# A change to a kernel

A Trainium2 kernel in raw Bass. Each change is traced through the code before it is run; then its result is given, and at the end why.

## The inputs

From the reference program:

~~~python
D_MODEL = 1024
BATCH = 1
SEQ = 512
DEPTH = 2
DEC_BATCH = 8
DEC_SEQ = 16
PAST_LEN = 256
CHUNK = 64
Q_BLOCK = 128
EPS = 1e-6
GLA_HEADS = 4
GLA_DK = 64
GLA_DV = 128
GLA_GATE_RANK = 16
GLA_GATE_NORM = 16.0
MLA_HEADS = 8
MLA_Q_LORA = 384
MLA_KV_LORA = 256
MLA_NOPE = 64
MLA_ROPE = 32
MLA_V = 64
MLA_SCALE = 1.0 / math.sqrt(MLA_NOPE + MLA_ROPE)
ROPE_BASE = 10000.0
MIX_WIDTH = GLA_HEADS * GLA_DV + MLA_HEADS * MLA_V
D_FF = 2816
N_MOD = 9
SPLITS = (GLA_HEADS * GLA_DK, GLA_HEADS * GLA_DK, GLA_HEADS * GLA_DV, GLA_GATE_RANK,
          GLA_HEADS * GLA_DV, MLA_Q_LORA, MLA_KV_LORA, MLA_ROPE)
IN_COLS = GLA_HEADS * (2 * GLA_DK + 2 * GLA_DV) + GLA_GATE_RANK + MLA_Q_LORA + MLA_KV_LORA + MLA_ROPE
kernel_name = 'hymba_gla_mla_macaron_stream'
_drawn_inputs = setup_inputs
def setup_inputs(seed: int = 0) -> dict:
    key = jax.random.key(seed)
    ks = jax.random.split(key, 24)
    def nrm(k, shape, scale=1.0):
        return jax.random.normal(k, shape, jnp.float32) * scale
    return {
        'x_prompt': nrm(ks[0], (BATCH, SEQ, D_MODEL)),
        'x_sample': nrm(ks[1], (DEC_BATCH, DEC_SEQ, D_MODEL)),
        'cache_ckv': nrm(ks[2], (DEPTH, DEC_BATCH, PAST_LEN, MLA_KV_LORA)),
        'cache_kpe': nrm(ks[3], (DEPTH, DEC_BATCH, PAST_LEN, MLA_ROPE)),
        'state_gla': nrm(ks[4], (DEPTH, DEC_BATCH, GLA_HEADS, GLA_DK, GLA_DV), 0.5),
        'c_prompt': nrm(ks[5], (BATCH, D_MODEL)),
        'c_sample': nrm(ks[6], (DEC_BATCH, D_MODEL)),
        'ln_g': 1.0 + nrm(ks[7], (DEPTH, 3, D_MODEL), 0.02),
        'w_ada': nrm(ks[8], (DEPTH, D_MODEL, N_MOD * D_MODEL), 0.3 * D_MODEL ** -0.5),
        'b_ada': nrm(ks[9], (DEPTH, N_MOD * D_MODEL), 0.01),
        'w_ffn1_in': nrm(ks[10], (DEPTH, D_MODEL, 2 * D_FF), D_MODEL ** -0.5),
        'w_ffn1_out': nrm(ks[11], (DEPTH, D_FF, D_MODEL), D_FF ** -0.5),
        'w_ffn2_in': nrm(ks[12], (DEPTH, D_MODEL, 2 * D_FF), D_MODEL ** -0.5),
        'w_ffn2_out': nrm(ks[13], (DEPTH, D_FF, D_MODEL), D_FF ** -0.5),
        'w_in': nrm(ks[14], (DEPTH, D_MODEL, IN_COLS), D_MODEL ** -0.5),
        'w_gk2': nrm(ks[15], (DEPTH, GLA_GATE_RANK, GLA_HEADS * GLA_DK), GLA_GATE_RANK ** -0.5),
        'b_gk2': nrm(ks[16], (DEPTH, GLA_HEADS * GLA_DK), 0.01),
        'gla_norm_g': 1.0 + nrm(ks[17], (DEPTH, GLA_DV), 0.02),
        'mla_qnorm_g': 1.0 + nrm(ks[18], (DEPTH, MLA_Q_LORA), 0.02),
        'w_uq': nrm(ks[19], (DEPTH, MLA_Q_LORA, MLA_HEADS * (MLA_NOPE + MLA_ROPE)), MLA_Q_LORA ** -0.5),
        'mla_kvnorm_g': 1.0 + nrm(ks[20], (DEPTH, MLA_KV_LORA), 0.02),
        'w_ukv': nrm(ks[21], (DEPTH, MLA_KV_LORA, MLA_HEADS * (MLA_NOPE + MLA_V)), MLA_KV_LORA ** -0.5),
        'w_out': nrm(ks[22], (DEPTH, MIX_WIDTH, D_MODEL), MIX_WIDTH ** -0.5),
        'final_g': 1.0 + nrm(ks[23], (D_MODEL,), 0.02),
    }
def setup_inputs(seed=0):
    import zlib
    import numpy as np
    out = dict(_drawn_inputs(seed))
    spreads = {}
    factors = {'b_gk2': 8.0,
     'gla_norm_g': 4.926,
     'mla_qnorm_g': 8.0,
     'mla_kvnorm_g': 2.942,
     'final_g': 2.895}
    for name, (base, spread) in spreads.items():
        noise = np.random.default_rng([zlib.crc32(name.encode()), seed]).standard_normal(out[name].shape)
        drawn = base * np.exp(spread * noise) if base else spread * noise
        out[name] = jnp.asarray(drawn.astype(out[name].dtype))
    for name, factor in factors.items():
        out[name] = (out[name] * factor).astype(out[name].dtype)
    return out
~~~

## The kernel

This version passes the check below. Parts that the changes do not touch are left out, as marked.

~~~python
from contextlib import ExitStack
import concourse.bass as bass
from concourse import mybir
F32 = mybir.dt.float32
F32R = mybir.dt.float32r
ALU = mybir.AluOpType
ACT = mybir.ActivationFunctionType
AX = mybir.AxisListType
P = 128
D = 1024
DC = D // P
SEQ, NDEC, DSEQ, PAST = 512, 8, 16, 256
NT = SEQ + NDEC * DSEQ
HALF = NT // 2
HP1 = SEQ - HALF
NS = 1 + NDEC
DEPTH = 2
NFF = 22
PORT = (8, 8, 6)
PBASE = (0, 8, 16)
FFN_U = 2 * NFF + 3 * DC
MIX_U = 32
MIX_T = DC
OUT_T = 6 * DC + MIX_T
LAYER_U = 2 * FFN_U + MIX_U
# ... lines 26 to 33 left out
CH, SUB = 64, 16
NCH, NSUB = SEQ // CH, CH // SUB
GH, GK, GV, GR = 4, 64, 128, 16
MH, NOPE, ROPE, MV = 8, 64, 32, 64
QL, KL = 3, 2
# ... lines 39 to 44 left out
U_S, U_GQ, U_GK, U_GOG, U_GV, U_CQ, U_CKV, U_UQ, U_UK, U_UV, U_OUT = 0, 1, 3, 5, 9, 13, 16, 18, 22, 23, 24
class Signal:
    def __init__(self, sem, per_layer):
        self.sem, self.per_layer, self.sent = sem, per_layer, 0
    def send(self, ins):
        ins.then_inc(self.sem, 1)
        self.sent += 1
    def wait(self, eng, l, k):
        assert 0 <= k < self.per_layer
        eng.wait_ge(self.sem, l * self.per_layer + (k + 1))
    def last(self, eng, l):
        self.wait(eng, l, self.sent - 1)
def build(nc, xT, cT, lng, bada, fing, selc, wmain, wada, scanm, gk2_in, gains_in, tri_in, bd_in, seqm_in,
          ident_in, mrow_in, cs_in, ukT, wuv_in, past_kT, past_v, past_pe, s0_in,
          y_out, ckv_out, kpe_out, glap_out, glas_out):
    with ExitStack() as ctx:
# ... lines 61 to 73 left out
        bank = [ctx.enter_context(nc.psum_tensor(f"bank{i}", [P, 512], F32)) for i in range(8)]
# ... lines 75 to 101 left out
        gain = new("gain", [P, 8])
# ... lines 103 to 141 left out
        cq = in_a("cq", [P, QL, NT], 0)
        ckv = in_a("ckv", [P, KL, NT], 8192)
        gq = in_a("gq", [P, 2, NT], 15360)
        gk = in_a("gk", [P, 2, NT], 20480)
        gb = in_a("gb", [P, 2, NT], 25600)
        gog = in_a("gog", [P, GH, NT], 30720)
# ... lines 148 to 155 left out
        v_g = in_b("v_g", [P, 5, GH * GV], 0)
# ... lines 157 to 159 left out
        kd_t = in_b("kd_t", [P, 4, 2, P], 25600)
# ... lines 161 to 169 left out
        kg = in_b("kg", [P, NT], 52736)
        q_h = in_b("q_h", [96, MH, NT], 0)
        k_h = in_b("k_h", [96, MH, SEQ], 20480)
# ... lines 173 to 176 left out
        c_hi = in_n("c_hi", [P, KL, NT], 0, 0, F32R)
        c_lo = in_n("c_lo", [P, KL, NT], 1, 0, F32R)
        o_sq = in_n("o_sq", [P, 2 * NT], 0, 2)
        o_rs = in_n("o_rs", [P, 2 * NT], 1, 2)
        qn_hi = in_n("qn_hi", [P, QL, NT], 0, 4, F32R)
        qn_lo = in_n("qn_lo", [P, QL, NT], 1, 4, F32R)
# ... lines 183 to 188 left out
        o_hi = in_n("o_hi", [P, DC, NT], 0, 0, F32R)
        o_lo = in_n("o_lo", [P, DC, NT], 1, 0, F32R)
# ... lines 191 to 193 left out
        wslot_free = sem("wslot_free")
# ... lines 195 to 232 left out
        def signal(name, per_layer):
            signals.append(Signal(sem(name), per_layer))
            return signals[-1]
        cst_in = sem("cst_in")
        proj_mm = signal("proj_mm", 14)
        z_mm = signal("z_mm", 4)
        gv_mm = signal("gv_mm", 4)
# ... lines 240 to 243 left out
        kdt_mm = signal("kdt_mm", 4)
        ds_mm = signal("ds_mm", 8)
# ... lines 246 to 248 left out
        k_mm = signal("k_mm", 3)
# ... lines 250 to 256 left out
        gqk_out = signal("gqk_out", 8)
# ... lines 258 to 261 left out
        lsq = signal("lsq", 5)
        lrs = signal("lrs", 8)
        kdt_out = signal("kdt_out", 4)
# ... lines 265 to 271 stand in the diff
        pt_out = signal("pt_out", 40)
        chi_out = signal("chi_out", 5)
        ohi_out = signal("ohi_out", 9)
        s_out = signal("s_out", 2)
        z_out = signal("z_out", 4)
        gv_out = signal("gv_out", 5)
        ckv_ev = signal("ckv_ev", 4)
# ... lines 279 to 283 left out
        qk_ready = signal("qk_ready", 8)
        zeroed = signal("zeroed", 1)
# ... lines 286 to 288 left out
        gla_fin = signal("gla_fin", 6)
        lat_n = signal("lat_n", 10)
        clo = signal("clo", 5)
        rope_done = signal("rope_done", 16)
        kpe_done = signal("kpe_done", 2)
# ... lines 294 to 299 left out
        olo = signal("olo", 9)
        scan_in, cs_ld, uk_in, uv_in, kv_st, gla_st, s_in = (
            sem(n) for n in ("scan_in", "cs_ld", "uk_in", "uv_in", "kv_st", "gla_st", "s_in"))
# ... lines 303 to 314 left out
        GLA_BANKS = (dict(A=4, AS=5, KT=0, KTS=(7, 0), DS=(1, 2), DSS=(3, 6), O=(4, 5, 7), ST=(1, 2, 3)),
# ... lines 316 to 320 left out
        cols = (slice(0, HALF), slice(HALF, NT))
# ... lines 322 to 372 left out
        def _(pool):
# ... lines 374 to 377 left out
            def norm_samples(g, wait_x):
                sv = us[:].rearrange("p m (i t) -> p m i t", t=DSEQ)
# ... lines 380 to 404 left out
        def _(act):
# ... lines 406 to 419 left out
            def last_squares(g, at):
                act.wait_ge(acc_done, 8 * g + DC - 3)
                for s in range(2):
# ... lines 423 to 428 left out
                    act.activation(sq[(DC - 1) % 2][:, cols[s]], x[:, DC - 1, cols[s]], ACT.Square).then_inc(sq_done, 1)
# ... lines 430 to 436 left out
            def norm_hi(g):
                for k in range(2 * DC):
# ... lines 439 to 442 left out
                    if k == DC:
                        act.wait_ge(us_step, 3 * g + 3)
                        act.copy(n_hi[:, :, SEQ:NT], us[:]).then_inc(nhi_s_done, 1)
            def ffn(l, f):
                for p in range(3):
# ... lines 448 to 451 left out
                    with act.Fori(0, PORT[p] // 2) as i:
                        for q in range(2):
                            if f == 0 and q == 0:
                                ada_in(i, 0)
                            for s in range(2):
                                hp = half_pair(l, f, p, 2 * i + q, s)
                                if s == 0:
                                    act.wait_ge(gate_done, pair(l, f, p, 2 * i + q) + 1)
                                else:
                                    act.wait_ge(wslot_free, unit(l, f, p, 0) + 4 * i + 2 * q + 6)
                                act.wait_ge(gate_free, hp + 1)
                                act.activation(sil[s][:], bank[2 * s][:, 0:HALF], ACT.Silu).then_inc(sil_done, 1)
# ... lines 464 to 478 left out
            def mix_act(l):
                def feed(k):
                    split_hi(l * LAYER_U + FFN_U + k + LEAD, l * (LAYER_U // 2) + (FFN_U + k + LEAD) // 2, k % 4)
                def tile_done(s, n, k):
                    if s == 0:
                        proj_mm.wait(act, l, n)
                    else:
                        act.wait_ge(wslot_free, l * LAYER_U + FFN_U + k + 5)
                def exp_decay(dst, src):
                    e_done.send(act.activation(dst, src, ACT.Exp, scale=1.0 / GATE_NORM))
# ... lines 489 to 495 stand in the diff
                def key_exps(j):
                    dec.wait(act, l, 3 * j + 1)
                    exp_decay(k_sub[:], k_sub[:])
                    dec.wait(act, l, 3 * j + 2)
                    exp_decay(k_dec[:], k_dec[:])
# ... lines 501 to 503 left out
                act.dma_start(w_gk[:], gk2_in[bass.ds(l, 1)].rearrange("l r c -> (l r) c")).then_inc(scan_in, 16)
                act.dma_start(s_s[:], s0_in[bass.ds(2 * l, 1)].rearrange("l p i v -> (l p) i v")).then_inc(s_in, 16)
# ... lines 506 to 540 left out
                act.wait_ge(wslot_free, l * LAYER_U + FFN_U + U_CKV + 1 + 5)
                for c in range(QL + KL):
                    if c < QL:
                        cq_out.wait(act, l, 5)
                        src = cq[:, c, :]
                    else:
                        ckv_ev.wait(act, l, 3)
                        src = ckv[:, c - QL, :]
# ... lines 549 to 553 left out
                for i in range(4):
                    b = bank[(1, 2, 3, 6)[i]][:, 0:HALF]
                    lat_mm.wait(act, l, i)
                    lrs.send(act.activation(b, b, ACT.Ln, bias=eps[:, 0:1], scale=1.0 / ((QL if i < 2 else KL) * P)))
                for i in range(4):
# ... lines 559 to 564 stand in the diff
                    lat_n.wait(act, l, 2 * c + 1)
                    chi_out.send(act.copy(qn_hi[:, c, :], cq[:, c, :]))
                for c in range(KL):
                    lat_n.wait(act, l, 6 + 2 * c + 1)
                    chi_out.send(act.copy(c_hi[:, c, :], ckv[:, c, :]))
                clo.wait(act, l, 2)
                act.dma_start(uk_t[:], ukT[bass.ds(l, 1)].rearrange("l r h c -> (l r) h c")).then_inc(uk_in, 16)
                lat_n.wait(act, l, 9)
# ... lines 573 to 589 stand in the diff
                            gla_fin.wait(act, l, i)
                        osq.send(act.activation(o_sq[:, c0:c1], bank[g["O"][i]][:, 0:c1 - c0], ACT.Square))
# ... lines 592 to 609 left out
                qk_ready.wait(act, l, 7)
                ds_mm.wait(act, l, 7)
                kdt_mm.wait(act, l, 3)
                att_mm.wait(act, l, 3)
                act.dma_start(cs[:], cs_in).then_inc(cs_ld, 16)
                for h in range(MH):
# ... lines 616 to 618 left out
                    for s in range(2):
                        if h % 2 and s:
                            act.wait_ge(wslot_free, l * LAYER_U + FFN_U + U_UQ + h // 2 + 5)
                        else:
                            q_mm.wait(act, l, 3 * (h // 2) + 2 * (h % 2) + s)
# ... lines 624 to 648 stand in the diff
                        s_mm.wait(act, l, i - NPB)
                    at = l * NDEC + i
                    for dst, src in ((pk_t[n][:], past_kT[bass.ds(at, 1)].rearrange("a p c n -> (a p) c n")),
                                     (pp_t[n][NOPE:96, :], past_pe[bass.ds(at, 1)].rearrange("a p n -> (a p) n"))):
                        act.dma_start(dst, src).then_inc(keys_in[n], 16)
                def load_values(i):
# ... lines 655 to 657 left out
                    act.dma_start(pv[n][:], past_v[bass.ds(l * NDEC + i, 1)].rearrange("a p c n -> (a p) c n"))\
                        .then_inc(vals_in[n], 16)
                act.wait_ge(gla_st, 64 * l + 64)
# ... lines 661 to 676 stand in the diff
                        n, b = it % 4, bank[SBANKS[it % 4]]
                        p_max.wait(act, l, it)
# ... lines 679 to 696 left out
                    if 2 <= it < 42:
# ... lines 698 to 704 left out
                        else:
                            qt = (jt - NDEC) % 4
                            if jt >= NDEC + 3:
                                pv_mm.wait(act, l, jt - NDEC - 3)
                            pt_out.send(act.copy(pt_p[jt % 3][:, 0:qt + 1, :],
                                                 b[:, 0:P * (qt + 1)].rearrange("p (c t) -> p c t", t=P)))
                    if NPB <= it + 4 < NDEC:
                        load_keys(it + 4)
                    if NPB <= it + 1 < NDEC:
                        load_values(it + 1)
                    if it == NDEC + 7:
                        uv_mm.wait(act, l, 0)
                        ohi_out.send(act.copy(o_hi[:, 4:8, SEQ:NT], bank[1][:, :].rearrange("p (c t) -> p c t", t=P)))
                    hp = (it - 5 - NDEC - 7) // 8
                    if it == NDEC + 8 * hp + 12 and 0 <= hp < 4:
                        pv_mm.wait(act, l, 8 * hp + 7)
# ... lines 721 to 755 left out
        def _(pe):
            pe.sem_inc(wslot_free, 4)
# ... lines 758 to 787 left out
            def ffn(l, f):
                g = 3 * l + 2 * f
                for p in range(3):
# ... lines 791 to 822 left out
                    for m in range(DC):
                        slot = (2 * PORT[p] + m) % 4
                        pe.wait_ge(wlo_done, unit(l, f, p, 2 * PORT[p] + m) + 1)
                        for s in range(2):
# ... lines 827 to 834 left out
                            mm.then_inc(wslot_free if s else out_done, 1)
            def mix_pe(l):
                def unit_in(k):
                    pe.wait_ge(wlo_done, l * LAYER_U + FFN_U + k + 1)
                def tile(k, n, chunks, first, r_hi, r_lo, banks, waits, s0):
                    slot = k % 4
                    for s in range(2):
# ... lines 842 to 846 left out
                        if s == 1 and first + chunks == n:
                            mm.then_inc(wslot_free, 1)
                        else:
                            s0.send(mm)
                def proj(k, banks, waits):
                    unit_in(k)
                    tile(k, DC, DC, 0, n_hi, n_lo, banks, waits, proj_mm)
# ... lines 854 to 856 left out
                for s in range(2):
                    for c in range(DC):
                        tokens_in(3 * l + 1, s, c)
                        for k in (U_S, U_GQ):
                            mm = mm3(bank[2 * k + s][:, 0:HALF], k % 4, c, n_hi[:, c, cols[s]], n_lo[:, c, cols[s]],
                                     c == 0, c == DC - 1)
                            if c == DC - 1:
                                mm.then_inc(wslot_free, 1) if s else proj_mm.send(mm)
# ... lines 865 to 877 left out
                for q in range(4):
                    unit_in(U_GV + q)
                    slot = (U_GV + q) % 4
                    for t in range(5):
# ... lines 882 to 893 left out
                        if t == 4:
                            mm.then_inc(wslot_free, 1)
# ... lines 896 to 899 left out
                proj(U_CQ + 2, (5, 0), (((gv_out, 1),), ((gv_out, 2),)))
                proj(U_CKV, (1, 2), (((gv_out, 3),), ((gv_out, 4),)))
                proj(U_CKV + 1, (3, 6), (((cq_out, 0),), ((cq_out, 1),)))
# ... lines 903 to 909 stand in the diff
                    else:
                        kdt_out.wait(pe, l, 1)
                        ds_out.wait(pe, l, 3)
                    for n in range(NCH):
                        for i in range(NSUB):
                            ln = SUB * (i + 1)
                            at = NCH * SUB * i * (i + 1) // 2 + n * ln
                            r0, c0 = CH * (n % 2), (n // 2) * P + i * SUB
                            dst = bank[b["A"]][r0:r0 + ln, :].rearrange("p (n h t) -> p n h t", n=4, h=2)[
                                :, n // 2, :, i * SUB:(i + 1) * SUB]
                            t0 = n * CH + i * SUB
                            mm = pe.matmul(dst, k_sub[:, at:at + ln], q_sub[:, :, t0:t0 + SUB], start=True, stop=True)
                    att_mm.send(mm)
                    att_mm.send(pe.matmul(bank[b["AS"]][:, 0:2 * P], k_sub[:, KHAT[NSUB]:KHAT[NSUB] + P],
# ... lines 924 to 930 stand in the diff
                        orn.wait(pe, l, 0)
                    for t in range(4):
                        mm = pe.transpose(bank[b["KT"]][:, t * P:(t + 1) * P], k_dec[:, t * P:(t + 1) * P], ident[:])
                    kdt_mm.send(mm)
                    k, o = b["KTS"]
                    if j:
                        o_mul.wait(pe, l, 0)
                    kdt_mm.send(pe.transpose(bank[k][:, o:o + P], k_dec[:, SEQ:NT], ident[:]))
                def gla_states(j):
                    b = GLA_BANKS[j]
                    kdt_out.wait(pe, l, 2 * j + 1)
# ... lines 942 to 948 stand in the diff
                            for hh in range(2):
                                h = 2 * j + hh
                                mm = pe.matmul(bank[b["DS"][q]][GK * hh:GK * hh + GK, (n % 4) * GV:(n % 4 + 1) * GV],
                                               kd_t[:, n // 2, n % 2, GK * hh:GK * hh + GK],
                                               v_g[:, n // 2, h * GV:(h + 1) * GV], start=True, stop=True)
                        ds_mm.send(mm)
                    kds_out.wait(pe, l, j)
                    for q in range(2):
                        if j == 0:
                            lat_n.wait(pe, l, 9)
                        elif q == 1:
                            o_mul.wait(pe, l, 0)
                        for i in range(4 * q, 4 * q + 4):
                            for hh in range(2):
                                h = 2 * j + hh
                                mm = pe.matmul(bank[b["DSS"][q]][GK * hh:GK * hh + GK, (i % 4) * GV:(i % 4 + 1) * GV],
                                               kd_s[:, i, GK * hh:GK * hh + GK], v_g[:, 4, h * GV:(h + 1) * GV],
                                               start=True, stop=True)
# ... lines 967 to 973 stand in the diff
                        if j:
                            o_mul.wait(pe, l, 1 + q)
# ... lines 976 to 1004 left out
                def gla_stats(j):
                    b = GLA_BANKS[j]
                    for i, (c0, c1) in enumerate(OSPAN):
                        osq.wait(pe, l, 3 * j + i)
                        if j == 0:
                            ds_out.wait(pe, l, (0, 1, 2)[i])
                        else:
                            ds_out.wait(pe, l, (4, 5, 5)[i])
                            att_out.wait(pe, l, 3)
# ... lines 1014 to 1019 stand in the diff
                        ckv_ev.wait(pe, l, 3)
                    first, last, b0 = (c == 0, c == QL - 1, (1, 2)) if c < QL else (c == QL, c == QL + KL - 1, (3, 6))
                    for s in range(2):
                        mm = pe.matmul(bank[b0[s]][:, 0:HALF], ones[:], lat_sq[c % 2][:, cols[s]], start=first, stop=last)
                        if last:
# ... lines 1025 to 1036 stand in the diff
                        unit_in(k)
                    if h == 0:
                        clo.wait(pe, l, 2)
# ... lines 1040 to 1045 left out
                    tile(k, 6, QL, 3 * (h % 2), qn_hi, qn_lo, QBANKS[h], waits, q_mm)
                unit_in(U_UK)
                clo.wait(pe, l, 4)
                for hp in range(4):
# ... lines 1050 to 1055 left out
                    mm.then_inc(wslot_free, 1) if hp == 3 else k_mm.send(mm)
                unit_in(U_UV)
                slot = U_UV % 4
                for t in range(4):
# ... lines 1060 to 1070 left out
                    mm.then_inc(wslot_free, 1) if t == 3 else v_mm.send(mm)
# ... lines 1072 to 1076 left out
                for n in range(4):
                    kh_out.wait(pe, l, 2 * n + 1)
# ... lines 1079 to 1083 left out
                def scores(it):
# ... lines 1085 to 1091 left out
                    if it < NDEC:
# ... lines 1093 to 1104 left out
                        pe.matmul(b[:, 0:PAST], q, pp_t[n][NOPE:96, :], start=False, stop=True, skip_group_check=True)
                        s_mm.send(pe.matmul(b[:, PAST:PAST + DSEQ], q, kg[NOPE:96, new], start=False, stop=True,
                                            skip_group_check=True))
# ... lines 1108 to 1114 stand in the diff
                        s_mm.send(pe.matmul(b[:, w - CH:w], mrow[0:1, 0:P], mrow[0:1, P:P + CH], start=False, stop=True,
                                            skip_group_check=True))
                def transposes(it):
# ... lines 1118 to 1123 left out
                    src, n = (p_s[it % 4], 3) if it < NDEC else (p_p[it % 4], (it - NDEC) % 4 + 1)
# ... lines 1125 to 1127 left out
                def values(it):
# ... lines 1129 to 1146 left out
                    hp, r0 = h // 2, MV * (h % 2)
# ... lines 1148 to 1171 left out
                for m in range(DC):
                    unit_in(U_OUT + m)
                    if m == 0:
                        olo.wait(pe, l, 8)
                        p_exp.wait(pe, l, 39)
                    for s in range(2):
# ... lines 1178 to 1183 left out
                        mm.then_inc(wslot_free if s else out_done, 1)
# ... lines 1185 to 1208 left out
        def _(dve):
# ... lines 1210 to 1236 left out
            def norm_apply(l, k, ready):
# ... lines 1238 to 1245 left out
                def lo(k):
# ... lines 1247 to 1295 left out
            def ffn(l, f):
                for p in range(3):
                    with dve.Fori(0, PORT[p] // 2) as i:
                        t = DEPTH * ADA_PRO + l * ADA_IN + PBASE[p] // 2 + i
                        for q in range(2):
# ... lines 1301 to 1303 left out
                            for s in range(2):
                                if f == 0 and q == 1 and s == 1:
                                    ada_evict(t)
                                hp = half_pair(l, f, p, 2 * i + q, s)
# ... lines 1308 to 1311 left out
                                dve.wait_ge(gate_free, hp + 3)
                                hid = bass.ds(2 * i + q, 1)
                                dve.tensor_copy(h_hi[:, hid, cols[s]], hf[s][:].unsqueeze(1)).then_inc(hhi_done, 1)
                                dve.wait_ge(hhi_done, hp + 1)
# ... lines 1316 to 1333 left out
            def mix_dve(l):
# ... lines 1335 to 1337 left out
                def used(k):
                    dve.wait_ge(wslot_free, l * LAYER_U + FFN_U + k + 5)
# ... lines 1340 to 1347 left out
                for s in range(2):
                    if s == 0:
                        proj_mm.wait(dve, l, 0)
# ... lines 1351 to 1368 left out
                def decays_in(j):
                    b = gb[:, j, :]
                    if j:
                        kdt_mm.wait(dve, l, 1)
                        att_mm.wait(dve, l, 1)
                    v = b.rearrange("p (n t) -> p n t", t=SUB)
                    ref = v[:, :, SUB // 2 - 1:SUB // 2]
                    dec.send(dve.tensor_tensor(k_dec[:].rearrange("p (n t) -> p n t", t=SUB), v,
                                               ref.broadcast_to((P, NT // SUB, SUB)), ALU.subtract))
                    blk = b[:, 0:SEQ].rearrange("p (n t) -> p n t", t=CH)
                    for i in range(NSUB):
                        ln, r = SUB * (i + 1), SUB * i + SUB // 2 - 1
                        dst = k_sub[:, KHAT[i]:KHAT[i + 1]].rearrange("p (n t) -> p n t", t=ln)
                        dve.tensor_tensor(dst, blk[:, :, r:r + 1].broadcast_to((P, NCH, ln)), blk[:, :, 0:ln],
                                          ALU.subtract)
                    sv = b[:, SEQ:NT].rearrange("p (n t) -> p n t", t=DSEQ)
# ... lines 1385 to 1394 stand in the diff
                        o_mm.wait(dve, l, 2)
                    dve.tensor_copy(elast[:, 0:NCH].unsqueeze(2),
                                    e_b[:, 0:SEQ].rearrange("p (n t) -> p n t", t=CH)[:, :, CH - 1:CH])
                    dve.tensor_copy(elast[:, NCH:NCH + NDEC].unsqueeze(2),
                                    e_b[:, SEQ:NT].rearrange("p (n t) -> p n t", t=DSEQ)[:, :, DSEQ - 1:DSEQ])
# ... lines 1400 to 1405 stand in the diff
                    qk_ready.last(dve, l)
                    dve.tensor_tensor(k_dec[:, 0:SEQ].rearrange("p (n t) -> p n t", t=CH),
# ... lines 1408 to 1412 left out
                    for i in range(NSUB):
                        ln = SUB * (i + 1)
                        dst = k_sub[:, KHAT[i]:KHAT[i + 1]].rearrange("p (n t) -> p n t", t=ln)
                        dve.tensor_tensor(dst, dst, kb[:, :, 0:ln], ALU.mult)
                    dst = k_sub[:, KHAT[NSUB]:KHAT[NSUB] + P]
# ... lines 1418 to 1456 stand in the diff
                    if j:
                        o_mm.wait(dve, l, 2)
                    src = bank[b["A"]][:, :].rearrange("p (n h t) -> p n h t", n=4, h=2)
                    for par in range(2):
                        for i in range(NSUB):
                            r = slice(CH * par, CH * par + SUB * (i + 1))
                            t = slice(i * SUB, (i + 1) * SUB)
                            ta = slice(CH * par + i * SUB, CH * par + (i + 1) * SUB)
                            ln = SUB * (i + 1)
                            m = tri[r, t].unsqueeze(1).unsqueeze(1).broadcast_to((ln, 4, 2, SUB))
                            ins = dve.tensor_tensor(att[r, 0:4, :, ta], src[r, :, :, t], m, ALU.mult)
                    att_out.send(ins)
                    att_mm.wait(dve, l, 2 * j + 1)
                    att_out.send(dve.tensor_tensor(att[:, 4, :, :],
                                                   bank[b["AS"]][:, 0:2 * P].rearrange("p (h t) -> p h t", h=2),
                                                   bd[:].unsqueeze(1).broadcast_to((P, 2, P)), ALU.mult))
                    kdt_mm.wait(dve, l, 2 * j + 1)
                    if j:
                        ds_mm.wait(dve, l, 3)
                    k, o = b["KTS"]
                    kds_out.send(dve.tensor_tensor(kd_s[:], bank[k][:, o:o + P].unsqueeze(1).broadcast_to((P, NDEC, P)),
                                                   seqm[:].unsqueeze(2).broadcast_to((P, NDEC, P)), ALU.mult))
                def gla_carry(j):
                    b = GLA_BANKS[j]
                    if j:
                        o_mm.wait(dve, l, 1)
                        dve.wait_ge(gla_st, 64 * l + 32)
                    for n in range(NCH):
                        if n % 4 == 0:
                            ds_mm.wait(dve, l, 4 * j + n // 4)
                        add = bank[b["DS"][n // 4]][:, (n % 4) * GV:(n % 4 + 1) * GV]
                        if n == 0:
                            ins = dve.tensor_copy(s_p[:, 0, :], add)
                        else:
                            ins = dve.scalar_tensor_tensor(out=s_p[:, n, :], in0=s_p[:, n - 1, :],
                                                           scalar=elast[:, n:n + 1], in1=add, op0=ALU.mult, op1=ALU.add)
                        if n % 4 == 3:
                            ds_out.send(ins)
# ... lines 1495 to 1500 stand in the diff
                                          .broadcast_to((P, NDEC, GV)), ALU.mult))
                    for q in range(2):
                        ds_mm.wait(dve, l, 4 * j + 2 + q)
                        t = s_s[:, 4 * q:4 * q + 4, :]
                        ds_out.send(dve.tensor_tensor(t, t, bank[b["DSS"][q]][:, :].rearrange("p (i v) -> p i v", v=GV),
                                                      ALU.add))
                def gla_finish(j):
                    b = GLA_BANKS[j]
                    for i, (c0, c1) in enumerate(OSPAN):
# ... lines 1510 to 1512 left out
                        o_mul.last(dve, l)
                        t0, n = (0, 256, 512)[i], (c1 - c0) // 2
# ... lines 1515 to 1528 stand in the diff
                dve.wait_ge(gla_st, gla_st_all)
                def rope(lo, hi, c, dst, scale, sg):
# ... lines 1531 to 1538 left out
                for h in range(MH):
                    for s in range(2):
# ... lines 1541 to 1543 left out
                            q_mm.wait(dve, l, 3 * (h // 2) + 2 * (h % 2) + s)
                        b = bank[QBANKS[h][s]]
# ... lines 1546 to 1560 stand in the diff
                qa_mm.wait(dve, l, 3)
                for it in range(40 + 6):
                    if it < 40:
# ... lines 1564 to 1575 left out
                    if 1 <= it < 41:
# ... lines 1577 to 1584 left out
                            t = p_s[n][:]
                        else:
                            own(dve.reciprocal(rsum[:, n:n + 1], psums[:, n:n + 1]))
                            t = p_p[n][:, 0:P * ((jt - NDEC) % 4 + 1)]
                        p_norm.send(dve.tensor_scalar(t, t, rsum[:, n:n + 1], None, ALU.mult))
                    jo = it - 4
                    if 0 <= jo < NDEC:
                        ol_mm.wait(dve, l, jo)
                        ol_out.send(dve.tensor_copy(o_lat[:, :, :, DSEQ * jo:DSEQ * (jo + 1)],
                                                    bank[(1, 4)[jo % 2]][:, 0:KL * P]
                                                    .rearrange("p (c h t) -> p c h t", c=KL, t=DSEQ)))
                    if it == NDEC + 7:
                        ohi_out.wait(dve, l, 4)
                        olo.send(dve.tensor_tensor(o_lo[:, 4:8, SEQ:NT], bank[1][:, :].rearrange("p (c t) -> p c t", t=P),
                                                   o_hi[:, 4:8, SEQ:NT].bitcast(F32), ALU.subtract))
                    hp = (it - 5 - NDEC - 7) // 8
                    if it == NDEC + 8 * hp + 12 and 0 <= hp < 4:
                        ohi_out.wait(dve, l, 5 + hp)
# ... lines 1603 to 1653 left out
            for m in range(DC):
                for s in range(2):
                    dve.wait_ge(rstd_done, 2 * g + s + 1)
                    dve.scalar_tensor_tensor(out=y_sb[:, m, cols[s]], in0=x[:, m, cols[s]], scalar=fin_g[:, m:m + 1],
                                             in1=rstd[:, cols[s]], op0=ALU.mult, op1=ALU.mult).then_inc(y_done, 1)
# ... lines 1659 to 1661 left out
def layout(inputs):
# ... lines 1663 to 1681 left out
    for l in range(DEPTH):
        for nm in ("1", "mix", "2"):
            if nm == "mix":
                w = f["w_in"][l]
                o = np.cumsum([0, GH * GK, GH * GK, GH * GV, GR, GH * GV, QL * P, KL * P, ROPE])
                gq, gk, gv, glr, gog, cq, ckv, kpe = (w[:, o[i]:o[i + 1]] for i in range(8))
# ... lines 1688 to 1724 left out
    ckv, kpe = f["cache_ckv"], f["cache_kpe"]
# ... lines 1726 to 1732 left out
def shape_constants():
# ... lines 1734 to 1743 left out
    cs[NOPE:96] = np.tile(np.cos(ang), (2, 1))
# ... lines 1745 to 1757 left out
def kernel(**inputs):
# ... lines 1759 to 1773 left out
    ckv = r["ckv"].transpose(0, 3, 2, 1).reshape(DEPTH, NT, KL * P)
# ... lines 1775 to 1780 left out
~~~

## The check

Each version is built for the chip and then run in the instruction-level simulator with its race detector on. The run must end, and the outputs must be finite and agree with the reference within bounds. A version can fail by a data race, a semaphore race, a deadlock, NaN or inf, wrong values, a read of memory that it has not written, or a refusal by the build. The simulator fills memory that was never written with NaN and refuses most reads of bytes that still belong to an earlier tile. The race detector takes semaphore waits and drains, with what follows from them, as order. Queue order serves between TensorE's matmuls and transposes, except in the row-tile case below; on another engine it does not order a compute instruction's write after an earlier compute instruction's read, whatever the distance. It also counts as data races, when nothing orders them, two engines on one PSUM bank and 32-partition quadrant, reads included; two matmuls from different row tiles of one tiling mode into one bank and quadrant; and two Pool instructions in which different Q7 cores both read or both write the same 16 partitions, the cores being counted from each operand's start partition. A wait on an engine's compute instruction covers its earlier compute instructions. Most reads of SBUF or PSUM bytes last written under another tensor's name are refused, padding included.

## Change 1, to the kernel above

~~~diff
--- before.py
+++ after.py
@@ -265,7 +265,8 @@
         osq = signal("osq", 6)
         orn = signal("orn", 12)
         qh_out = signal("qh_out", 16)
-        kh_out = signal("kh_out", 9)
+        kh_out = signal("kh_out", 8)
+        kpe_out_done = signal("kpe_out_done", 1)
         qa_out = signal("qa_out", 4)
         p_exp = signal("p_exp", 40)
         p_exp_a = signal("p_exp_a", 8)
@@ -489,7 +490,7 @@
                 def query_exps(j):
                     scan_done.wait(act, l, j)
                     if j:
-                        qk_ready.wait(act, l, 0)
+                        qk_ready.wait(act, l, 3)
                     exp_decay(e_b[:], gb[:, j, :])
                     dec.wait(act, l, 3 * j)
                     exp_decay(k_dec[:], k_dec[:])
@@ -559,6 +560,17 @@
                     b = bank[(1, 2, 3, 6)[i]][:, 0:HALF]
                     lrs.wait(act, l, i)
                     lrs.send(act.activation(b, b, ACT.Exp, scale=-0.5))
+                def block_keys(j):
+                    kdt_mm.wait(act, l, 2 * j)
+                    zeroed.wait(act, l, 0)
+                    if j:
+                        ds_mm.wait(act, l, 1)
+                    src = bank[GLA_BANKS[j]["KT"]][:, :].rearrange("p (t k) -> p t k", k=P)
+                    kdt_out.send(act.copy(kd_t[0:CH, :, 0, :], src[0:CH]))
+                    kdt_out.send(act.copy(kd_t[CH:P, :, 1, :], src[CH:P]))
+                block_keys(0)
+                query_exps(1)
+                key_exps(1)
                 feed(16)
                 feed(17)
                 for c in range(QL):
@@ -573,17 +585,8 @@
                 act.dma_start(ckv_out[bass.ds(l, 1)].rearrange("l p c n -> (l p) c n"), ckv[:]).then_inc(kv_st, 16)
                 for j in range(2):
                     g = GLA_BANKS[j]
-                    kt, (kts, ko) = bank[g["KT"]], g["KTS"]
-                    kdt_mm.wait(act, l, 2 * j)
-                    zeroed.wait(act, l, 0)
                     if j:
-                        ds_mm.wait(act, l, 1)
-                    src = kt[:, :].rearrange("p (t k) -> p t k", k=P)
-                    kdt_out.send(act.copy(kd_t[0:CH, :, 0, :], src[0:CH]))
-                    kdt_out.send(act.copy(kd_t[CH:P, :, 1, :], src[CH:P]))
-                    if j == 0:
-                        query_exps(1)
-                        key_exps(1)
+                        block_keys(1)
                     for i, (c0, c1) in enumerate(OSPAN):
                         o_mm.wait(act, l, 3 * j + i)
                         if j:
@@ -624,25 +627,13 @@
                         if h == 0 and s == 0:
                             o_mm.wait(act, l, 5)
                         qh_out.send(act.mul(q_h[0:NOPE, h, cols[s]], bank[QBANKS[h][s]][0:NOPE, 0:HALF], MLA_SCALE))
-                feed(20)
-                for hp in range(4):
-                    if hp < 3:
-                        k_mm.wait(act, l, hp)
-                    else:
-                        act.wait_ge(wslot_free, l * LAYER_U + FFN_U + U_UK + 5)
-                    b = bank[(1, 4, 2, 3)[hp]]
-                    kh_out.send(act.copy(k_h[0:NOPE, 2 * hp, :], b[0:NOPE, :]))
-                    kh_out.send(act.copy(k_h[0:NOPE, 2 * hp + 1, :], b[NOPE:P, :]))
-                feed(21)
-                feed(22)
-                feed(23)
-                kpe_done.wait(act, l, 1)
-                act.dma_start(kpe_out[bass.ds(l, 1)].rearrange("l r n -> (l r) n"), kg[NOPE:96, :]).then_inc(kv_st, 16)
-                kh_out.send(act.copy(k_h[NOPE:96, :, :], kg[NOPE:96, 0:SEQ].unsqueeze(1).broadcast_to((ROPE, MH, SEQ))))
-                act.wait_ge(wslot_free, l * LAYER_U + FFN_U + U_UV + 5)
-                gla_fin.wait(act, l, 5)
-                for h in range(GH):
-                    ohi_out.send(act.copy(o_hi[:, h, :], gog[:, h, :]))
+                    if h == 2:
+                        kpe_done.wait(act, l, 1)
+                        act.dma_start(kpe_out[bass.ds(l, 1)].rearrange("l r n -> (l r) n"), kg[NOPE:96, :])\
+                            .then_inc(kv_st, 16)
+                    if h == 7:
+                        kpe_out_done.send(act.copy(k_h[NOPE:96, :, :], kg[NOPE:96, 0:SEQ].unsqueeze(1)
+                                                   .broadcast_to((ROPE, MH, SEQ))))
                 def load_keys(i):
                     n = i % NPB
                     if i >= NPB:
@@ -661,16 +652,32 @@
                 for i in range(NPB):
                     load_keys(i)
                     load_values(i)
+                gla_fin.wait(act, l, 5)
+                for h in (2, 3):
+                    ohi_out.send(act.copy(o_hi[:, h, :], gog[:, h, :]))
+                feed(20)
+                for hp in range(4):
+                    if hp < 3:
+                        k_mm.wait(act, l, hp)
+                    else:
+                        act.wait_ge(wslot_free, l * LAYER_U + FFN_U + U_UK + 5)
+                    b = bank[(1, 4, 2, 3)[hp]]
+                    kh_out.send(act.copy(k_h[0:NOPE, 2 * hp, :], b[0:NOPE, :]))
+                    kh_out.send(act.copy(k_h[0:NOPE, 2 * hp + 1, :], b[NOPE:P, :]))
+                feed(21)
+                act.wait_ge(wslot_free, l * LAYER_U + FFN_U + U_UV + 5)
+                for h in (0, 1):
+                    ohi_out.send(act.copy(o_hi[:, h, :], gog[:, h, :]))
                 rope_done.wait(act, l, 15)
                 act.dma_start(w_uv[:], wuv_in[bass.ds(l, 1)].rearrange("l p c n -> (l p) c n")).then_inc(uv_in, 16)
                 for n in range(4):
                     qa_mm.wait(act, l, n)
-                    if n == 0:
-                        gla_fin.wait(act, l, 5)
                     c, hh = n // 2, n % 2
                     qa_out.send(act.copy(q_abs[:, c, :, 4 * hh * DSEQ:(4 * hh + 4) * DSEQ]
                                          .rearrange("p i (h t) -> p h i t", t=DSEQ),
                                          bank[(1, 4, 2, 3)[n]][:, :].rearrange("p (h i t) -> p h i t", h=4, t=DSEQ)))
+                feed(22)
+                feed(23)
                 for it in range(40 + 6):
                     if it < 40:
                         smp = it < NDEC
@@ -903,7 +910,6 @@
                 def gla_att(j):
                     b = GLA_BANKS[j]
                     qk_ready.wait(pe, l, 4 * j + 1)
-                    qk_ready.wait(pe, l, 4 * j + 2)
                     zeroed.wait(pe, l, 0)
                     if j == 0:
                         cq_out.wait(pe, l, 4)
@@ -924,7 +930,7 @@
                                           q_sub[:, :, SEQ:NT], start=True, stop=True))
                 def gla_keys(j):
                     b = GLA_BANKS[j]
-                    qk_ready.wait(pe, l, 4 * j + 3)
+                    qk_ready.wait(pe, l, 4 * j + 2)
                     if j == 0:
                         cq_out.wait(pe, l, 5)
                     else:
@@ -942,7 +948,7 @@
                     gv_out.wait(pe, l, 4)
                     for q in range(2):
                         if j == 0:
-                            lat_n.wait(pe, l, (3, 5)[q])
+                            lat_n.wait(pe, l, (4, 5)[q])
                         else:
                             orn.wait(pe, l, (1, 2)[q])
                         for n in range(4 * q, 4 * q + 4):
@@ -967,7 +973,7 @@
                         ds_mm.send(mm)
                 def gla_out(j):
                     b = GLA_BANKS[j]
-                    qk_ready.wait(pe, l, 4 * j)
+                    qk_ready.wait(pe, l, 4 * j + 3)
                     for q in range(2):
                         att_out.wait(pe, l, 2 * j)
                         ds_out.wait(pe, l, 4 * j + q)
@@ -1014,6 +1020,8 @@
                             kds_out.wait(pe, l, 1)
                         ost_mm.send(pe.matmul(bank[b["ST"][i]][:, 0:c1 - c0], ones[:], o_sq[:, c0:c1],
                                               start=True, stop=True))
+                gla_att(0)
+                gla_keys(0)
                 for c in range(QL + KL):
                     lsq.wait(pe, l, c)
                     if c == 0:
@@ -1025,12 +1033,14 @@
                             lat_mm.send(mm)
                     if c < 2:
                         lat_mm_sq.send(mm)
-                for j in range(2):
-                    gla_att(j)
-                    gla_keys(j)
-                    gla_states(j)
-                    gla_out(j)
-                    gla_stats(j)
+                gla_states(0)
+                gla_out(0)
+                gla_att(1)
+                gla_stats(0)
+                gla_keys(1)
+                gla_states(1)
+                gla_out(1)
+                gla_stats(1)
                 for h in range(MH):
                     k = U_UQ + h // 2
                     if h % 2 == 0:
@@ -1108,7 +1118,7 @@
                     else:
                         h, qt = (it - NDEC) // 4, (it - NDEC) % 4
                         if it == NDEC:
-                            kh_out.wait(pe, l, 8)
+                            kpe_out_done.wait(pe, l, 0)
                         w = P * (qt + 1)
                         pe.matmul(b[:, 0:w], q_h[:, h, qt * P:(qt + 1) * P], k_h[:, h, 0:w], start=True, stop=False,
                                   skip_group_check=True)
@@ -1385,10 +1395,7 @@
                     dec.send(dve.tensor_tensor(k_sub[:, KHAT[NSUB]:KHAT[NSUB] + P].rearrange("p (n t) -> p n t", t=DSEQ),
                                                sv[:, :, SUB // 2 - 1:SUB // 2].broadcast_to((P, NDEC, DSEQ)), sv,
                                                ALU.subtract))
-                def decays_out(j):
-                    b = gb[:, j, :]
-                    blk = b[:, 0:SEQ].rearrange("p (n t) -> p n t", t=CH)
-                    sv = b[:, SEQ:NT].rearrange("p (n t) -> p n t", t=DSEQ)
+                def block_queries(j):
                     e_done.wait(dve, l, 4 * j)
                     if j:
                         ds_out.wait(dve, l, 3)
@@ -1400,6 +1407,11 @@
                     zeroed.wait(dve, l, 0)
                     dve.tensor_tensor(q_blk[0:GK, 0, :], gq[0:GK, j, :], e_b[0:GK, :], ALU.mult)
                     qk_ready.send(dve.tensor_tensor(q_blk[GK:P, 1, :], gq[GK:P, j, :], e_b[GK:P, :], ALU.mult))
+                def decays_out(j):
+                    b = gb[:, j, :]
+                    blk = b[:, 0:SEQ].rearrange("p (n t) -> p n t", t=CH)
+                    sv = b[:, SEQ:NT].rearrange("p (n t) -> p n t", t=DSEQ)
+                    zeroed.wait(dve, l, 0)
                     e_done.wait(dve, l, 4 * j + 1)
                     dve.tensor_tensor(q_sub[0:GK, 0, :], gq[0:GK, j, :], k_dec[0:GK, :], ALU.mult)
                     qk_ready.send(dve.tensor_tensor(q_sub[GK:P, 1, :], gq[GK:P, j, :], k_dec[GK:P, :], ALU.mult))
@@ -1418,39 +1430,6 @@
                     qk_ready.send(dve.tensor_tensor(dst, dst, gk[:, j, SEQ:NT], ALU.mult))
                     e_done.wait(dve, l, 4 * j + 3)
                     qk_ready.send(dve.tensor_tensor(k_dec[:], k_dec[:], gk[:, j, :], ALU.mult))
-                decays_in(0)
-                for t in range(5):
-                    if t < 4:
-                        gv_mm.wait(dve, l, t)
-                    else:
-                        used(U_GV + 3)
-                    gv_out.send(dve.tensor_copy(v_g[:, t, :], bank[(4, 5, 0, 1, 2)[t]][:, :]))
-                gqk_out.wait(dve, l, 7)
-                decays_out(0)
-                for c in range(KL):
-                    for s in range(2):
-                        if s == 0:
-                            proj_mm.wait(dve, l, 12 + c)
-                        else:
-                            used(U_CKV + c)
-                        ckv_ev.send(dve.tensor_copy(ckv[:, c, cols[s]], bank[((1, 2), (3, 6))[c][s]][:, 0:HALF]))
-                ckv_ev.last(dve, l)
-                lsq.wait(dve, l, 4)
-                for c in range(QL + KL):
-                    for s in range(2):
-                        i = s if c < QL else 2 + s
-                        lrs.wait(dve, l, 4 + i)
-                        t = cq[:, c, cols[s]] if c < QL else ckv[:, c - QL, cols[s]]
-                        lat_n.send(dve.scalar_tensor_tensor(out=t, in0=t, scalar=gain[:, 3 + c:4 + c],
-                                                            in1=bank[(1, 2, 3, 6)[i]][:, 0:HALF],
-                                                            op0=ALU.mult, op1=ALU.mult))
-                for c in range(QL + KL):
-                    chi_out.wait(dve, l, c)
-                    t, hi, lo = (cq[:, c, :], qn_hi[:, c, :], qn_lo[:, c, :]) if c < QL else \
-                        (ckv[:, c - QL, :], c_hi[:, c - QL, :], c_lo[:, c - QL, :])
-                    if c == 0:
-                        lat_n.last(dve, l)
-                    clo.send(dve.tensor_tensor(lo, t, hi.bitcast(F32), ALU.subtract))
                 def gla_scores(j):
                     b = GLA_BANKS[j]
                     att_mm.wait(dve, l, 2 * j)
@@ -1495,6 +1474,8 @@
                             ds_out.last(dve, l)
                         else:
                             own(ins)
+                def sample_states(j):
+                    b = GLA_BANKS[j]
                     o_mm.wait(dve, l, 3 * j + 2)
                     dve.wait_ge(s_in, 32 * l + 16 * j + 16)
                     own(dve.tensor_tensor(s_s[:], s_s[:], elast[:, NCH:NCH + NDEC].unsqueeze(2)
@@ -1515,14 +1496,51 @@
                         t = gog[:, 2 * j:2 * j + 2, t0:t0 + n]
                         gla_fin.send(dve.scalar_tensor_tensor(out=t, in0=o_sq[:, c0:c1].rearrange("p (h t) -> p h t", h=2),
                                                               scalar=gain[:, 2:3], in1=t, op0=ALU.mult, op1=ALU.mult))
+                decays_in(0)
+                for t in range(5):
+                    if t < 4:
+                        gv_mm.wait(dve, l, t)
+                    else:
+                        used(U_GV + 3)
+                    gv_out.send(dve.tensor_copy(v_g[:, t, :], bank[(4, 5, 0, 1, 2)[t]][:, :]))
+                gqk_out.wait(dve, l, 7)
+                decays_out(0)
+                block_queries(0)
+                for c in range(KL):
+                    for s in range(2):
+                        if s == 0:
+                            proj_mm.wait(dve, l, 12 + c)
+                        else:
+                            used(U_CKV + c)
+                        ckv_ev.send(dve.tensor_copy(ckv[:, c, cols[s]], bank[((1, 2), (3, 6))[c][s]][:, 0:HALF]))
+                ckv_ev.last(dve, l)
+                gla_scores(0)
+                decays_in(1)
+                lsq.wait(dve, l, 4)
+                for c in range(QL + KL):
+                    for s in range(2):
+                        i = s if c < QL else 2 + s
+                        lrs.wait(dve, l, 4 + i)
+                        t = cq[:, c, cols[s]] if c < QL else ckv[:, c - QL, cols[s]]
+                        lat_n.send(dve.scalar_tensor_tensor(out=t, in0=t, scalar=gain[:, 3 + c:4 + c],
+                                                            in1=bank[(1, 2, 3, 6)[i]][:, 0:HALF],
+                                                            op0=ALU.mult, op1=ALU.mult))
+                gla_carry(0)
+                decays_out(1)
+                for c in range(QL + KL):
+                    chi_out.wait(dve, l, c)
+                    t, hi, lo = (cq[:, c, :], qn_hi[:, c, :], qn_lo[:, c, :]) if c < QL else \
+                        (ckv[:, c - QL, :], c_hi[:, c - QL, :], c_lo[:, c - QL, :])
+                    if c == 0:
+                        lat_n.last(dve, l)
+                    clo.send(dve.tensor_tensor(lo, t, hi.bitcast(F32), ALU.subtract))
+                sample_states(0)
+                block_queries(1)
                 gog_out.wait(dve, l, 7)
-                gla_scores(0)
-                gla_carry(0)
-                decays_in(1)
-                decays_out(1)
                 gla_finish(0)
                 gla_scores(1)
                 gla_carry(1)
+                sample_states(1)
                 gla_finish(1)
                 dve.wait_ge(cs_ld, 16 * l + 16)
                 gla_st_all = 64 * l + 64
@@ -1546,15 +1564,19 @@
                         rope(b[NOPE:96, 0:HALF], b[96:P, 0:HALF], cols[s], q_h[NOPE:96, h, cols[s]], MLA_SCALE, rope_done)
                 qpe_out.send(dve.tensor_copy(q_pe[NOPE:96, :, :].rearrange("p i (h t) -> p h i t", t=DSEQ),
                                              q_h[NOPE:96, :, SEQ:NT].rearrange("p h (i t) -> p h i t", t=DSEQ)))
+                def gla_low(n, h):
+                    ohi_out.wait(dve, l, n)
+                    olo.send(dve.tensor_tensor(o_lo[:, h, :], gog[:, h, :], o_hi[:, h, :].bitcast(F32), ALU.subtract))
+                gla_low(0, 2)
+                gla_low(1, 3)
                 for t in range(4):
                     if t < 3:
                         v_mm.wait(dve, l, t)
                     else:
                         used(U_UV)
                     vm_out.send(dve.tensor_copy(v_m[:, t, :], bank[(6, 5, 7, 0)[t]][:, :]))
-                for h in range(GH):
-                    ohi_out.wait(dve, l, h)
-                    olo.send(dve.tensor_tensor(o_lo[:, h, :], gog[:, h, :], o_hi[:, h, :].bitcast(F32), ALU.subtract))
+                gla_low(2, 0)
+                gla_low(3, 1)
                 olo.last(dve, l)
                 cn_mm.wait(dve, l, 0)
                 cn_out.send(dve.tensor_copy(cn_t[:], bank[6][:, 0:KL * P]))
~~~

### Trace

1. The diff in order.
- Signals: `kh_out` goes from 9 to 8, and `kpe_out_done` (1) is new.
- ACT: `query_exps(1)` waits `qk_ready` 3. `block_keys(0)`, `query_exps(1)` and `key_exps(1)` move ahead of `feed(16)`.
- ACT heads: the `kg` store moves to h==2 and the `k_h[NOPE:96]` copy to h==7. Cache loads precede the `k_h` copies. `o_hi` is written in the order 2, 3, 0, 1. `feed(22)` and `feed(23)` follow `q_abs`.
- PE: `qk_ready` indices change, DS[0] waits `lat_n` 4, att/keys(0) precede the latent sums, att(1) precedes stats(0), and scores wait `kpe_out_done`.
- DVE: `block_queries` and `sample_states` are split off, the GLA steps are interleaved, and `gla_low` runs 2, 3, then 0, 1.

2. `qk_ready` numbering. `decays_out(j)` sends q_sub (4j), k_sub (4j+1) and k_dec (4j+2), and `block_queries(j)` sends q_blk (4j+3). PE att waits 4j+1, keys 4j+2 and out 4j+3. DVE calls out(0), blk(0), out(1), blk(1), giving 0..7. Each wait names its data. `qk_ready.last` after q_sub waits index 0, then 4, before k_dec is rewritten.

3. `e_b` and `elast`. Can `query_exps(1)` overwrite `e_b` early? It waits index 3, sent after the elast copies and both q_blk products. For j=1, `block_queries` waits `e_done` 4, `ds_out` 3 and `o_mm` 2, and `sample_states(0)` has sent `ds_out` 3 just before. `gla_carry(0)` reads `elast` after `ckv_ev.last`, a wait on a later DVE instruction. For j=1 `o_mul.last` in finish(0) stands between. Closed.

4. Does PE att(0) ahead of the latent sums hang? With keys(0) it needs `qk_ready` 1 and 2, hence `e_done` 1..3. The first head pair's exponentials are called in left-out ACT lines. DVE's `decays_out(0)` preceded `ckv_ev` before, and PE needs `gv_out` 4 for the last ckv projection, so those calls had to come before the ckv squares. The printed ACT wait for unit `U_CKV + 1` heads the squares loop, and the five lines hidden in that loop hold its wait and square. Nothing printed puts them later. `cq_out` 5 is sent before that loop too, since the loop waits for it.

5. The middle chain. ACT sends lrs 0..7, then block_keys(0) (`kdt_mm` 0, sent by keys(0)), then query_exps(1) (`qk_ready` 3, `dec` 3), then key_exps(1) (`dec` 4 and 5). `dec` 5 comes from `decays_out(1)`, behind lat_n (lrs 4..7, already sent) and carry(0) (`ds_mm` 0, 1). PE sends those after `kdt_out` 1, `gv_out` 4 and `lat_n` 4, 5, all available. ACT goes on to chi_out, DVE does clo, then sample_states(0) with `o_mm` 2. gla_out(0) needs `qk_ready` 3, `att_out` 0 and `ds_out` 0, 1, all earlier. att(1) waits `ds_out` 3, which needs nothing after it on PE. No cycle.

6. Banks. cq normalisation reads bank 1 at lat_n 0, 2, 4 and bank 2 at 1, 3, 5, so (4, 5) is right for DS=(1,2). DSS=(3,6) waits 9. Stats(0) writes ST 1, 2, 3 after `ds_out` 0, 1, 2. Could att(1), now before it, own bank 3? The row for j=1 is left out. The old order ran stats(0) first, with ACT then working on bank 3, and for bank releases att(1) waited only `kdt_out` 1 and `ds_out` 3. Those releases fit banks 0 and 6, whereas bank 3 would have needed an `orn` wait. Thus stats(0) does not overwrite the new scores.

7. Early `att`, `kd_s`. Does scores(0) land on something live such as `lat_sq`? Known sizes in the b area: v_g 10240, kd_t 25600 to 29696, kg at 52736. Adding att 5120, q_blk 5120, q_sub 5120, kd_t 4096, kd_s 4096, k_sub 5632, k_dec 2560, e_b 2560, s_p 4096 and s_s 4096 to v_g gives 52736, exactly kg's offset. That fits separate places; the offsets are left out. `zeroed` is waited in decays_out(0), before scores(0).

8. decays_in(1) before carry(0) rewrites k_dec and k_sub; it waits `kdt_mm` 1 and `att_mm` 1, after PE's last reads. q_sub for j=1 is rewritten later still. q_blk and s_s wait `o_mm` 2; kd_s waits `ds_mm` 3.

9. `kpe_done` at h==2. If DVE roped kpe after the heads, PE would wait for banks and ACT for kpe. Nothing printed after the head loop sends it, and lines 1541 to 1543 fit the `if`, `used`, `else` of the head waits, so on DVE it lies in 1531 to 1538, before the heads. The `k_h[NOPE:96]` copy spans 20480 to 36864; its overlaid readers are covered by `att_mm` 3, `kdt_mm` 3, `ds_mm` 7 and `o_mm` 5.

10. `k_h` readers. `kpe_out_done` now precedes the nope copies, so it does not cover them. PE's `kh_out.wait(pe, l, 2 * n + 1)` reaches 7 at n=3, before scores. Eight sends match eight slots.

11. Cache loads now precede UK/UV. Their placement is left out. `gla_st`, `o_mm` 5, `qk_ready` 7, and `kpe_done` (behind gla_finish(1) on DVE) come first. `ckv`'s store has no extra wait in either version.

12. o_hi. Chunks 2, 3 overlay o_sq, whose last DVE read is gla_fin 5, waited. Chunks 0, 1 overlay c_hi, read by UK and UV; the UV `wslot_free` wait precedes them. o_lo 2, 3 come after DVE's reads of o_rs, and o_lo 0, 1 after `ohi_out` 2, 3. gla_low(0, 2) before the v_m copies needs only gla_fin and loads, so there is no loop.

13. Feeds. `feed(k)` uses slot k%4 for unit k+LEAD, which fits LEAD 4, so UK and UV are fed by 18 and 19. `feed(22)` and `feed(23)` supply 26 and 27, needed only by the output projection. Pool's queue order is left out; no printed line makes q_abs depend on those feeds.

14. Forecast: the reorder appears consistently re-indexed. The riskiest new access is ACT's early rewrite of `e_b`, closed by `qk_ready.wait(act, l, 3)`. Left-out placements of the cache tiles and Pool order leave some doubt.

Verdict before the run: it passes the check (chance of passing: 77 in 100).

### Result

The version passed the check.

## Why change 1 passed

A near version failed with a data race:

~~~text
PsumBankConflict: PSUM bank conflict (core 0): PE WRITE(bank1) and the earlier DVE READ(bank1) both use PSUM bank 1, partitions 0-31, and nothing orders them: the earlier instruction is DVE instruction #543 and engine PE is only synchronized with DVE instructions through #542.
[cut]
~~~

From that version to this one (the hunks that bear on the fault; 7 others are left out):

~~~diff
--- before.py
+++ after.py
@@ -946,5 +949,5 @@
                     for q in range(2):
                         if j == 0:
-                            lat_n.wait(pe, l, (3, 5)[q])
+                            lat_n.wait(pe, l, (4, 5)[q])
                         else:
                             orn.wait(pe, l, (1, 2)[q])
~~~

The easiest place to break is PSUM bank 1 in the first head pair's `gla_states`. The latent scaling reads `bank[(1, 2, 3, 6)[i]]`, so for cq bank 1 is read at `lat_n` 0, 2 and 4, and bank 2 at 1, 3 and 5. PE then writes banks 1 and 2 through `DS=(1, 2)`.

In the kernel before the change, `(3, 5)[q]` sufficed. `gla_states` first waits `kdt_out` 1, and ACT sent that only after `lat_n.wait(act, l, 9)`. The change moves `block_keys(0)` ahead of the `chi_out` loop, so `kdt_out` 1 no longer implies any scaling is done. `lat_n.wait(pe, l, (4, 5)[q])` now has to cover the last bank 1 read itself, and it does. Banks 3 and 6 keep `lat_n.wait(pe, l, 9)`.

The near version kept `(3, 5)`. Its message has PE synchronized with DVE through #542, while #543 reads bank 1. These are likely the operations that send `lat_n` 3 and `lat_n` 4. The 7 other hunks are not printed; they are listed as not bearing on the fault.

The rule comes from the check: two engines on one bank and quadrant must be ordered. The Trainium skill's PSUM page says the same and measured a collision error for TensorE writes against VectorE reads. This kernel on a chip: not run.

The trace in hindsight. The forecast was right. Step 6 decided it: `lat_n` 0, 2, 4 on bank 1 makes `(4, 5)` right. It did not say that moving `block_keys(0)` removed the older cover through `kdt_out` 1, and step 14 ranked the `e_b` rewrite as riskier.

Step 4 is false in "PE needs `gv_out` 4 for the last ckv projection". `gv_out` 4 belongs to `proj(U_CKV, ...)`, the first of two; `U_CKV + 1` waits `cq_out` 0 and 1. The order follows without it, from `decays_out(0)` preceding `ckv_ev` in the old DVE order.

Steps 4, 5, 6, 7, 9, 11 and 13 lean partly on left-out lines. The pass settles, for the simulator, the doubts over bank 3, the tile placement, `kpe_done` and the Pool order.

To carry over. When a semaphore's send is moved earlier on its engine, list what its waiters got from it indirectly, and check that each waiter's own wait index reaches the last read of the exact bank it overwrites.
